# A change to a kernel

A Trainium2 kernel in raw Bass. Each change is traced through the code before it is run; then its result is given, and at the end why.

## The inputs

From the reference program:

~~~python
D_MODEL = 1024
BATCH = 1
SEQ = 2048
DEPTH = 1
CHUNK = 64
HEAD_DIM = 64
RMS_EPS = 1e-6
NEG_INF = -1e30
A_HEADS = 8
A_WIDTH = A_HEADS * HEAD_DIM
A_LEFT_CHUNKS = 8
A_BAND = (A_LEFT_CHUNKS + 1) * CHUNK
REL_CLIP = 256
REL_TABLE = 2 * REL_CLIP + 1
B_Q_HEADS = 8
B_KV_HEADS = 2
B_GROUP = B_Q_HEADS // B_KV_HEADS
B_WIDTH = B_Q_HEADS * HEAD_DIM
B_KV_WIDTH = B_KV_HEADS * HEAD_DIM
B_WINDOW = 128
B_WINDOW_CHUNKS = B_WINDOW // CHUNK
B_BAND = B_WINDOW_CHUNKS * CHUNK
N_BRANCHES = 2
IN_WIDTHS = (A_WIDTH, A_WIDTH, A_WIDTH, A_WIDTH,
             B_WIDTH, B_KV_WIDTH, B_KV_WIDTH, B_WIDTH,
             N_BRANCHES * D_MODEL)
IN_COLS = int(sum(IN_WIDTHS))
IN_SPLITS = [int(v) for v in np.cumsum(IN_WIDTHS)[:-1]]
ATTN_SCALE = HEAD_DIM ** -0.5
kernel_name = "hybrid_chunked_relbias_swa_sink_gated"
_drawn_inputs = setup_inputs
def setup_inputs(seed: int = 0) -> dict:
    key = jax.random.key(seed)
    ks = jax.random.split(key, 10)
    f32 = jnp.float32
    x = jax.random.normal(ks[0], (BATCH, SEQ, D_MODEL), f32)
    g_pre = 1.0 + 0.05 * jax.random.normal(ks[1], (DEPTH, D_MODEL), f32)
    w_in = jax.random.normal(ks[2], (DEPTH, D_MODEL, IN_COLS), f32) * D_MODEL ** -0.5
    rel_bias = 0.1 * jax.random.normal(ks[3], (DEPTH, A_HEADS, REL_TABLE), f32)
    sinks = 0.5 * jax.random.normal(ks[4], (DEPTH, B_Q_HEADS), f32)
    w_branch_a = jax.random.normal(ks[5], (DEPTH, A_WIDTH, D_MODEL), f32) * A_WIDTH ** -0.5
    w_branch_b = jax.random.normal(ks[6], (DEPTH, B_WIDTH, D_MODEL), f32) * B_WIDTH ** -0.5
    w_out = jax.random.normal(ks[7], (DEPTH, D_MODEL, D_MODEL), f32) * D_MODEL ** -0.5
    g_post = 1.0 + 0.05 * jax.random.normal(ks[8], (DEPTH, D_MODEL), f32)
    return {"x": x, "g_pre": g_pre, "w_in": w_in, "rel_bias": rel_bias, "sinks": sinks,
            "w_branch_a": w_branch_a, "w_branch_b": w_branch_b, "w_out": w_out,
            "g_post": g_post}
def setup_inputs(seed=0):
    import zlib
    import numpy as np
    out = dict(_drawn_inputs(seed))
    spreads = {}
    factors = {'rel_bias': 2.778, 'sinks': 4.803}
    for name, (base, spread) in spreads.items():
        noise = np.random.default_rng([zlib.crc32(name.encode()), seed]).standard_normal(out[name].shape)
        drawn = base * np.exp(spread * noise) if base else spread * noise
        out[name] = __import__('jax').numpy.asarray(drawn.astype(out[name].dtype))
    for name, factor in factors.items():
        out[name] = (out[name] * factor).astype(out[name].dtype)
    return out
~~~

## The kernel

This version passes the check below. Parts that the changes do not touch are left out, as marked.

~~~python
from contextlib import ExitStack
import concourse.bass as bass
from concourse import mybir
F32 = mybir.dt.float32
F32R = mybir.dt.float32r
ALU = mybir.AluOpType
ACT = mybir.ActivationFunctionType
AX = mybir.AxisListType
P = 128
D = 1024
KT = D // P
HD = 64
CHUNK = 64
NH = 8
HP = NH // 2
BLK = 512
TT = BLK // P
A_TILES = 5
A_KEYS = A_TILES * P
B_KEYS = 3 * CHUNK
REL = 513
REL_ROW = A_KEYS + P
REL_NEAR = REL_ROW - (A_KEYS - 1 - REL // 2)
EPS = 1e-6
MASKED = -1e30
FAR = 1e33
C_QA, C_KA, C_VA, C_ZA, C_QB, C_KB, C_VB, C_ZB, C_G = 0, 512, 1024, 1536, 2048, 2560, 2688, 2816, 3328
U_VA, U_KB, U_VB, U_KA, U_QA, U_QB, U_ZA, U_ZB, U_G, U_M, U_O, UNITS = 0, 4, 5, 6, 10, 14, 18, 22, 26, 42, 50, 58
T_GROUPS = (C_KA, C_QA, C_QB, C_ZA, C_ZB)
STEPS = TT * HP
BANK_VA = (4, 0, 5, 1)
BANK_KB, BANK_VB = 3, 2
BANK_T = (7, 6)
BANK_H = (4, 5, 6, 7, 0, 1, 2, 3)
BANK_PT = (4, 5)
BANK_Y, BANK_G = 6, 7
def slot_fill(u):
    order = [(U_VA, 0, 1), (U_VA + 2, 1, 1), (U_KB, 0, 1)]
    for u0 in range(U_KA, UNITS, 4):
        n = 2 if U_M <= u0 < U_O else 1
        order += [(u0, 0, n), (u0 + 2, 1, n)]
    count = [0, 0]
    for first, slot, n in order:
        count[slot] += n
        if first <= u < first + 2:
            return slot, count[slot]
    return count
FILLS = slot_fill(UNITS)
def build_block(nc, x, g_pre, w_in, rel_bias, sinks, w_branch_a, w_branch_b, w_out, g_post, out):
    S = x.shape[1]
    NB = S // BLK
    x_v = x.rearrange("a (b t p) d -> a b p t d", p=P, t=TT)[0]
# ... lines 53 to 57 left out
    rel_rows = nc.dram_tensor("rel_rows", (NH, P, REL_ROW), F32, kind="Internal").ap()
    with ExitStack() as ctx:
        def sb(name, shape, dt=F32):
            return ctx.enter_context(nc.sbuf_tensor(name, shape, dt))
        def sem(name):
            return ctx.enter_context(nc.semaphore(name))
        act_hi = sb("act_hi", [P, KT, BLK], F32R)
        act_lo = sb("act_lo", [P, KT, BLK], F32R)
        zx = sb("zx", [P, KT, BLK])
        x_rows = zx[:, :, :].rearrange("p k n -> p (k n)").rearrange("p (t d) -> p t d", t=TT)
        gates_at = -(-nc.sbuf_base // 32) * 32
        gates = sb("gates", [P, 2 * KT, BLK])
        m_parts = nc.alloc_sbuf_tensor_at("m_parts", [P, 2 * KT, BLK], F32R, offset=gates_at)
        q = sb("q", [P, 2 * HP, BLK])
        out_rows = q[:, :, :].rearrange("p k n -> p (k n)").rearrange("p (t d) -> p t d", t=TT)
        k_a = sb("k_a", [P, HP, 2 * BLK])
        v_a = sb("v_a", [P, 2 * TT, NH * HD])
        k_b = sb("k_b", [P, HD + BLK])
# ... lines 76 to 85 left out
        squares = sb("squares", [P, 1024])
# ... lines 87 to 96 left out
        ssx = sb("ssx", [P, TT])
# ... lines 98 to 102 left out
        rstd = sb("rstd", [P, TT])
        ps = ctx.enter_context(nc.psum_tensor("ps", [P, 8, 512], F32))
        scores = [ps[:, 2 * j:2 * j + 2, :].rearrange("p b n -> p (b n)") for j in range(2)]
        hi_r, lo_r = m_parts[:, 0:KT, :], m_parts[:, KT:2 * KT, :]
        def cols(w, slot):
            return w[:, slot, :].rearrange("p (k c) -> p k c", k=KT)
        def rows(w, slot):
            return w[:, slot, :].rearrange("p (k c) -> p k c", k=2)
        def as_f32(ap):
            return ap.bitcast(F32)
        def res_rows(t):
            return (pa[:, 0, :, :].rearrange("p j n -> p (j n)")[:, 0:D],
                    pa[:, 1, :, :].rearrange("p j n -> p (j n)")[:, 0:D],
                    pb[:, :, :, :].rearrange("p a j n -> p (a j n)"), y_rows[:, :])[t]
        def raw_cols(slot, half):
            return w_raw[:, slot, :].rearrange("p (k c) -> p k c", k=KT)[:, :, half * P:half * P + P]
        def raw_unit(u):
            slot, _ = slot_fill(u)
            half = u % 2
            if u < U_KB or u >= U_O:
                return w_raw[:, slot, half * 1024:half * 1024 + 1024]
            return raw_cols(slot, half)
        def part_unit(w, u):
            if u < U_KB or u >= U_O:
                return w[:, u % 2, :]
            return cols(w, u % 2)
        raw_full = [sem("raw_full0"), sem("raw_full1")]
        hi_ready = sem("hi_ready")
        lo_ready = sem("lo_ready")
        unit_done = sem("unit_done")
        x_full = sem("x_full")
        sq_done = sem("sq_done")
        var_x = sem("var_x")
        pow_done = sem("pow_done")
        newton = sem("newton")
        h_ready = sem("h_ready")
        turned = sem("turned")
        hT_hi = sem("hT_hi")
        hT_lo = sem("hT_lo")
# ... lines 142 to 161 left out
        yt_read = sem("yt_read")
        gate_read = sem("gate_read")
        yT_hi = sem("yT_hi")
        yT_lo = sem("yT_lo")
        merge_read = sem("merge_read")
# ... lines 167 to 172 left out
        weighed = sem("weighed")
# ... lines 174 to 176 left out
        ready = {n: sem(f"c_{n}") for n in ("dma", "ident0", "ident", "dist0", "dist1", "rel", "relrow", "relst",
                                            "bias", "mask", "nsink", "mhalf")}
        block = ctx.enter_context(nc.Block())
        @block.sync
        def _(sp):
            def pair(slot, srcs, b, before):
                if before is not None:
                    sp.wait_ge(hi_ready, b * UNITS + before)
                    sp.wait_ge(lo_ready, b * UNITS + before)
                for dst, src in srcs(w_raw[:, slot, :]):
                    sp.dma_start(dst, src).then_inc(raw_full[slot], 16)
            def w_cols(c):
                return lambda raw: [(raw.rearrange("p (k c) -> p k c", k=KT), w_in_v[:, :, c])]
            def w_rows(src, k, c):
                return lambda raw: [(raw.rearrange("p (k c) -> p k c", k=4), src[:, k:k + 4, c:c + 512])]
            def w_branches(c):
                def srcs(raw):
                    v = raw.rearrange("p (k c) -> p k c", k=KT)
                    return [(v[:, 0:4, :], wa_v[:, :, c]), (v[:, 4:8, :], wb_v[:, :, c])]
                return srcs
            def store_rows(b):
                for t in range(TT):
                    sp.wait_ge(added, b * TT + t + 1)
                    sp.dma_start(out_v[b][:, t, :], out_rows[:, t, :]).then_inc(stored, 16)
            def body(b, first, last):
                pair(0, w_rows(w_in_v, 0, C_VA), b, None if first else -2)
                pair(1, w_rows(w_in_v, 4, C_VA), b, None if first else 0)
                if not first:
                    store_rows(b - 1)
                pair(0, w_cols(slice(C_KB, C_KB + 256)), b, U_VA + 2)
                for n, c in enumerate(T_GROUPS):
                    u0 = U_KA + 4 * n
                    pair(0, w_cols(slice(c, c + 256)), b, u0 - 2 if n else U_KA)
                    pair(1, w_cols(slice(c + 256, c + 512)), b, u0 if n else U_KB)
                with sp.Fori(0, 4) as i:
                    bb = b * UNITS + i * 4 + U_G
                    for slot in range(2):
                        sp.wait_ge(hi_ready, bb + (2 * slot - 2))
                        sp.wait_ge(lo_ready, bb + (2 * slot - 2))
                        sp.dma_start(w_raw[:, slot, :].rearrange("p (k c) -> p k c", k=KT),
                                     w_in_v[:, :, bass.ds(i * 512 + (C_G + 256 * slot), 256)]).then_inc(raw_full[slot], 16)
                for u0 in range(U_M, U_O, 4):
                    for slot in range(2):
                        c = 128 * (u0 - U_M + 2 * slot)
                        pair(slot, w_branches(slice(c, c + 256)), b, u0 + 2 * slot - 2)
                    if u0 == U_M and not last:
                        sp.wait_ge(yT_hi, b * KT + KT)
                        sp.wait_ge(yT_lo, b * KT + KT)
                        sp.dma_start(x_rows, x_v[b + 1]).then_inc(x_full, 16)
                for u0 in range(U_O, UNITS, 4):
                    for slot in range(2):
                        if u0 + 2 * slot == UNITS - 2:
                            sp.wait_ge(m_lo, b * KT + KT)
                            sp.wait_ge(m_hi, b * KT + KT)
                            for t in range(TT):
                                sp.dma_start(res_rows(t), x_v[b][:, t, :]).then_inc(res_full, 16)
                        pair(slot, w_rows(w_out_v, 4 * slot, 128 * (u0 - U_O)), b, u0 + 2 * slot - 2)
            sp.dma_start(x_rows, x_v[0]).then_inc(x_full, 16)
            sp.dma_start(pa[0:NH, 0, 0, 0:REL], rel_bias[0]).then_inc(ready["rel"], 16)
            with nc.allow_non_contiguous_dma(reason="1024 words, once"):
                sp.dma_start(gpre[:, :], g_pre[0].rearrange("(k p) -> p k", p=P)).then_inc(ready["dma"], 16)
            sp.dma_start(sink[:, :, :].rearrange("p j i -> p (j i)"), sinks[0:1, :].broadcast_to([P, NH])).then_inc(ready["dma"], 16)
            sp.dma_start(gpost[:, :], g_post[0:1, :].broadcast_to([P, D])).then_inc(ready["dma"], 16)
# ... lines 240 to 246 left out
        def _(pool):
            def guess(sem, count):
                pool.wait_ge(sem, count)
                pool.tensor_tensor(r0[:, :], var[:, :], mhalf[:, :], ALU.pow).then_inc(pow_done, 1)
            def body(b, first, last):
                if not last:
                    guess(var_x, b + 2)
                guess(var_o, b + 1)
# ... lines 255 to 257 left out
            pool.affine_select(out=ident[:, :], in_=ident[:, :], compare_op=ALU.not_equal, fill=1.0, base=0,
                               pattern=[[-1, P]], channel_multiplier=1).then_inc(ready["ident"], 1)
            pool.iota(dist_b[:, :], pattern=[[-1, B_KEYS]], base=CHUNK, channel_multiplier=1,
                      allow_small_or_imprecise_dtypes=True).then_inc(ready["dist0"], 1)
            pool.wait_ge(ready["relrow"], 2)
            pool.dma_start(rel_rows, gates[0:NH, 0:2, :].rearrange("h a n -> h (a n)")[:, 0:REL_ROW]
                           .unsqueeze(1).broadcast_to([NH, P, REL_ROW])).then_inc(ready["relst"], 16)
            pool.wait_ge(ready["relst"], 16)
            pool.dma_start(bias_a[:, :, :], bass.AP(
                tensor=rel_rows.tensor, offset=P - 1,
# ... lines 268 to 270 left out
            for n, (place, value) in enumerate([(bias_a[0:HD, :, A_KEYS - CHUNK:A_KEYS], MASKED),
# ... lines 272 to 274 left out
                if n:
                    pool.wait_ge(ready["mask"], n)
                pool.memset(place, value).then_inc(ready["mask"], 1)
            pool.wait_ge(ready["mask"], 4)
            guess(var_x, 1)
            body(0, True, False)
            with pool.Fori(1, NB - 1) as b:
                body(b, False, False)
            body(NB - 1, False, True)
        @block.scalar
        def _(act):
            def split_hi(b, u, first, loop=0):
                slot, fill = slot_fill(u)
                act.wait_ge(raw_full[slot], b * (16 * FILLS[slot]) + loop * 16 + fill * 16)
                if not (first and u < 2):
                    act.wait_ge(unit_done, b * UNITS + loop * 4 + (u - 1))
                act.activation(part_unit(w_hi, u), raw_unit(u), ACT.Copy).then_inc(hi_ready, 1)
            def x_squares(b, outs):
                act.wait_ge(x_full, b * 16 + 16)
                if outs is not None:
                    act.wait_ge(out_sq, outs)
                for t in range(TT):
                    if t:
                        act.wait_ge(sq_done, b * TT + t)
                    act.activation(squares[:, :], x_rows[:, t, :], ACT.Square, accum_out=ssx[:, t:t + 1])\
                       .then_inc(sq_done, 1)
            def h_high(b):
                for k in range(KT):
                    act.wait_ge(turned, b * KT + k + 1)
                    act.activation(act_hi[:, k, :], ps[:, BANK_H[k], :], ACT.Copy, scale=gpre[:, k:k + 1])\
                       .then_inc(hT_hi, 1)
            def body(b, first, last):
                def exps(t, hp):
                    s = b * STEPS + t * HP + hp
                    par = hp % 2
                    n = t + 1 if first else A_TILES
                    nb = 2 * CHUNK if first and t == 0 else B_KEYS
                    act.wait_ge(nmax_a, s + 1)
                    for j in range(2):
                        act.activation(pa[:, par, j, 0:n * P], pa[:, par, j, 0:n * P], ACT.Exp, bias=nmax[:, j:j + 1],
                                       accum_out=rsum[:, par, j:j + 1]).then_inc(exp_a, 1)
                    act.wait_ge(nmax_b, s + 1)
                    for j in range(2):
                        act.activation(pb[:, par, j, B_KEYS - nb:B_KEYS], pb[:, par, j, B_KEYS - nb:B_KEYS], ACT.Exp,
                                       bias=nmax[:, 2 + j:3 + j], accum_out=rsum[:, par, 2 + j:3 + j]).then_inc(exp_b, 1)
                    act.wait_ge(sink_arg, s + 1)
                    act.activation(esink[:, :], esink[:, :], ACT.Exp).then_inc(exp_sink, 1)
                def step(i):
                    t, hp = divmod(i - 1, HP)
                    s = b * STEPS + i - 1
                    m = min(t + 1 if first else A_TILES, 4) * P
                    for j in range(2):
                        act.wait_ge(turn[j], s + 1)
                        act.activation(pa[:, hp % 2, j, 0:m], ps[:, BANK_PT[j], 0:m], ACT.Copy).then_inc(pt_ready[j], 1)
                    if i < STEPS:
                        exps(*divmod(i, HP))
                    act.wait_ge(unit_done, b * UNITS + (U_G + i))
                    act.activation(gates[:, i - 1, :], ps[:, BANK_G, :], ACT.Tanh, scale=0.5).then_inc(gate_read, 1)
                    split_hi(b, U_G + i + 1, first)
                for u in range(U_G):
                    if U_ZA <= u < U_G:
# ... lines 336 to 340 left out
                        exps(0, 0)
                for i in range(1, STEPS + 1):
                    step(i)
                for k in range(KT):
                    act.wait_ge(yt_read, b * (2 * TT) + 2 * TT)
                    act.activation(act_hi[:, k, :], zx[:, k, :], ACT.Copy).then_inc(yT_hi, 1)
                for c in range(KT):
                    act.wait_ge(m_sum, b * KT + c + 1)
                    act.activation(hi_r[:, c, :], pa[:, c % 2, 0, 0:BLK], ACT.Copy).then_inc(m_hi, 1)
                    split_hi(b, U_M + c + 2, first)
                    if c == 3 and not last:
                        x_squares(b + 1, None if first else b * (2 * TT))
                if not last:
                    h_high(b + 1)
                for u in range(U_O, UNITS):
                    if u + 2 < UNITS:
                        split_hi(b, u + 2, first)
                    elif not last:
                        split_hi(b + 1, u + 2 - UNITS, False)
                    if u == U_O + 3:
                        for t in range(TT):
                            square(b, last, t, 0)
                    if u == U_O + 1 and not last:
# ... lines 364 to 370 left out
            def square(b, last, t, half):
                n = half * TT + t
                act.wait_ge(unit_done, b * UNITS + (U_O + 4 + 4 * half))
                if n >= 2:
                    act.wait_ge(out_sq, b * (2 * TT) + (n - 1))
                else:
                    act.wait_ge(sq_done, b * TT + (TT if last else 2 * TT))
                act.activation(squares[:, 512 * (n % 2):512 * (n % 2) + 512], ps[:, t if half else 4 + t, :], ACT.Square,
                               accum_out=ssq[:, half, t:t + 1]).then_inc(out_sq, 1)
            split_hi(0, 0, True)
            split_hi(0, 1, True)
            x_squares(0, None)
            act.wait_ge(ready["dma"], 48)
            h_high(0)
            body(0, True, False)
            with act.Fori(1, NB - 1) as b:
                body(b, False, False)
            body(NB - 1, False, True)
        @block.vector
        def _(dve):
            def split_lo(b, u, t=0):
                dve.wait_ge(hi_ready, b * UNITS + t * 4 + (u + 1))
                dve.tensor_tensor(part_unit(w_lo, u), raw_unit(u), as_f32(part_unit(w_hi, u)), ALU.subtract)\
                   .then_inc(lo_ready, 1)
            def refine(n):
                dve.wait_ge(pow_done, n + 1)
                dve.tensor_tensor(r1[:, :], r0[:, :], r0[:, :], ALU.mult).then_inc(newton, 1)
                dve.wait_ge(newton, n * 4 + 1)
                dve.tensor_tensor(r1[:, :], r1[:, :], var[:, :], ALU.mult).then_inc(newton, 1)
                dve.wait_ge(newton, n * 4 + 2)
                dve.tensor_scalar(r1[:, :], r1[:, :], -0.5, 1.5, ALU.mult, ALU.add).then_inc(newton, 1)
                dve.wait_ge(newton, n * 4 + 3)
                dve.tensor_tensor(rstd[:, :], r1[:, :], r0[:, :], ALU.mult).then_inc(newton, 1)
                dve.wait_ge(newton, n * 4 + 4)
            def x_norm(b, n):
                dve.wait_ge(sq_done, b * TT + TT)
                dve.tensor_scalar(var[:, :], ssx[:, :], 1.0 / D, EPS, ALU.mult, ALU.add).then_inc(var_x, 1)
                refine(n)
                for t in range(TT):
                    dve.tensor_scalar(x_rows[:, t, :], x_rows[:, t, :], rstd[:, t:t + 1], None, ALU.mult)\
                       .then_inc(h_ready, 1)
            def h_low(b):
                for k in range(KT):
                    dve.wait_ge(hT_hi, b * KT + k + 1)
                    dve.scalar_tensor_tensor(out=act_lo[:, k, :], in0=ps[:, BANK_H[k], :], scalar=gpre[:, k:k + 1],
                                             in1=as_f32(act_hi[:, k, :]), op0=ALU.mult, op1=ALU.subtract)\
                       .then_inc(hT_lo, 1)
            def body(b, first, last):
                def scores_of(t, hp):
                    s = b * STEPS + t * HP + hp
                    par = hp % 2
                    n = t + 1 if first else A_TILES
                    b0 = CHUNK if first and t == 0 else 0
                    dve.wait_ge(qk_done, s + 1)
                    for j in range(2):
                        slope = 2.0 ** (-8.0 / NH * (hp + HP * j + 1))
                        dve.scalar_tensor_tensor(out=pb[:, par, j, b0:B_KEYS], in0=dist_b[:, b0:B_KEYS], scalar=-slope,
                                                 in1=scores[j][:, A_KEYS + b0:A_KEYS + B_KEYS],
                                                 op0=ALU.mult, op1=ALU.add).then_inc(biased_b, 1)
                    for j in range(2):
                        dve.tensor_tensor_reduce(pa[:, par, j, 0:n * P], scores[j][:, 0:n * P],
                                                 bias_a[:, 2 * hp + j, A_KEYS - n * P:A_KEYS], 1.0, -3e38,
                                                 ALU.add, ALU.max, rmax[:, j:j + 1]).then_inc(scores_read, 1)
                    dve.wait_ge(scores_read, s * 2 + 2)
                    dve.tensor_scalar(nmax[:, 0:2], rmax[:, 0:2], -1.0, None, ALU.mult).then_inc(nmax_a, 1)
                    dve.wait_ge(biased_b, s * 2 + 2)
                    dve.tensor_reduce(rmax[:, 2:4], pb[:, par, :, b0:B_KEYS], AX.X, ALU.max).then_inc(max_b, 1)
                    dve.wait_ge(max_b, s + 1)
                    dve.scalar_tensor_tensor(out=nmax[:, 2:4], in0=rmax[:, 2:4], scalar=-1.0, in1=nsink[:, :, hp],
                                             op0=ALU.mult, op1=ALU.min).then_inc(nmax_b, 1)
                    dve.wait_ge(nmax_b, s + 1)
                    dve.tensor_tensor(esink[:, :], sink[:, :, hp], nmax[:, 2:4], ALU.add).then_inc(sink_arg, 1)
# ... lines 443 to 463 left out
                def inverse_of(t, hp):
                    s = b * STEPS + t * HP + hp
                    par = hp % 2
                    dve.wait_ge(exp_sink, s + 1)
                    dve.tensor_tensor(rsum[:, par, 2:4], rsum[:, par, 2:4], esink[:, :], ALU.add).then_inc(sum_b, 1)
                    dve.wait_ge(sum_b, s + 1)
                    dve.reciprocal(rinv[:, :], rsum[:, par, :]).then_inc(inv_ready, 1)
                def gate_y(t):
                    for br in range(2):
                        z_t = zx[:, br * HP:br * HP + HP, t * P:t * P + P]
                        dve.wait_ge(yt_done, b * (2 * TT) + (t * 2 + br + 1))
                        dve.tensor_tensor(z_t, ps[:, BANK_PT[br], :].rearrange("p (k n) -> p k n", k=HP), z_t, ALU.mult)\
                           .then_inc(yt_read, 1)
                for u in range(U_G):
# ... lines 478 to 503 left out
                    elif u >= U_ZA:
                        n = u - U_ZA
                        dve.wait_ge(tanh_done, b * KT + n + 1)
                        dve.scalar_tensor_tensor(out=zx[:, n, :], in0=zx[:, n, :], scalar=1.0, in1=bank,
                                                 op0=ALU.add, op1=ALU.mult).then_inc(proj_read, 1)
                    split_lo(b, u + 2)
                    if u == U_G - 2:
                        scores_of(0, 0)
                    if u == U_VA + 3:
                        dve.wait_ge(unit_done, b * UNITS + u + 1)
                        if not first:
                            dve.wait_ge(shifted, b * 4)
# ... lines 516 to 525 left out
                    split_lo(b, U_G + i + 1)
                for k in range(KT):
                    dve.wait_ge(yT_hi, b * KT + k + 1)
                    dve.tensor_tensor(act_lo[:, k, :], zx[:, k, :], as_f32(act_hi[:, k, :]), ALU.subtract)\
                       .then_inc(yT_lo, 1)
                b_side = pb[:, 0, :, :].rearrange("p j n -> p (j n)")
                for c in range(KT):
                    m = pa[:, c % 2, 0, 0:BLK]
# ... lines 534 to 541 left out
                    split_lo(b, U_M + c + 2)
                    dve.wait_ge(m_hi, b * KT + c + 1)
                    dve.tensor_tensor(lo_r[:, c, :], m, as_f32(hi_r[:, c, :]), ALU.subtract).then_inc(m_lo, 1)
                    if c == 4 and not last:
                        x_norm(b + 1, 2 * b + 1)
                if not last:
                    h_low(b + 1)
                def weigh(t, half):
                    dve.wait_ge(out_sq, b * (2 * TT) + (half * TT + t + 1))
                    dve.tensor_tensor(out_rows[:, t, half * 512:half * 512 + 512], ps[:, t if half else 4 + t, :],
                                      gpost[:, half * 512:half * 512 + 512], ALU.mult).then_inc(weighed, 1)
                for u in range(U_O, UNITS):
                    if u + 2 < UNITS:
                        split_lo(b, u + 2)
                    elif not last:
                        split_lo(b + 1, u + 2 - UNITS)
                    if u == U_O + 3:
                        for t in range(TT):
                            weigh(t, 0)
                for t in range(TT):
# ... lines 562 to 568 left out
                for t in range(TT):
                    dve.scalar_tensor_tensor(out=out_rows[:, t, :], in0=out_rows[:, t, :], scalar=rstd[:, t:t + 1],
                                             in1=res_rows(t), op0=ALU.mult, op1=ALU.add).then_inc(added, 1)
            dve.wait_ge(ready["dma"], 48)
            dve.tensor_scalar(nsink[:, :, :], sink[:, :, :], -1.0, None, ALU.mult).then_inc(ready["nsink"], 1)
            far = REL_ROW - REL_NEAR
            rel_row = gates[0:NH, 0:2, :].rearrange("p a n -> p (a n)")
            dve.wait_ge(ready["rel"], 16)
            dve.tensor_copy(rel_row[:, 0:far], pa[0:NH, 0, 0, REL - 1:REL].broadcast_to([NH, far])).then_inc(ready["relrow"], 1)
            dve.tensor_copy(rel_row[:, far:REL_ROW], pa[0:NH, 0, 0, REL - REL_NEAR:REL][:, ::-1]).then_inc(ready["relrow"], 1)
            dve.wait_ge(ready["dist0"], 1)
            dve.scalar_tensor_tensor(out=dist_b[:, :], in0=dist_b[:, :], scalar=-1.0, in1=dist_b[:, :],
                                     op0=ALU.mult, op1=ALU.max).then_inc(ready["dist1"], 1)
            split_lo(0, 0)
            split_lo(0, 1)
            x_norm(0, 0)
            h_low(0)
            dve.wait_ge(ready["mask"], 4)
            body(0, True, False)
            with dve.Fori(1, NB - 1) as b:
                body(b, False, False)
            body(NB - 1, False, True)
        @block.tensor
        def _(pe):
            def three(out_ap, lhs, rhs, start, stop):
                (lh, ll), (rh, rl) = lhs, rhs
                pe.matmul(out_ap, lh, rh, start=start, stop=False)
                pe.matmul(out_ap, lh, rl, start=False, stop=False)
                return pe.matmul(out_ap, ll, rh, start=False, stop=stop)
            def w_tile(slot, k):
                return cols(w_hi, slot)[:, k, :], cols(w_lo, slot)[:, k, :]
            def w_row(slot, k):
                return rows(w_hi, slot)[:, k, :], rows(w_lo, slot)[:, k, :]
            def a_cols(k):
                return act_hi[:, k, :], act_lo[:, k, :]
            def a_tile(k, t):
                return act_hi[:, k, t * P:t * P + P], act_lo[:, k, t * P:t * P + P]
            def m_tile(k, t):
                return hi_r[:, k, t * P:t * P + P], lo_r[:, k, t * P:t * P + P]
            def turn_h(b, first):
                pe.wait_ge(h_ready, b * TT + TT)
                for k in range(KT):
                    if k == HP and not first:
                        pe.wait_ge(merge_read, b * KT)
                    for t in range(TT):
                        m = pe.transpose(ps[:, BANK_H[k], t * P:t * P + P], x_rows[:, t, k * P:k * P + P], ident[:, :])
                    m.then_inc(turned, 1)
            def body(b, first, last):
                if first:
                    pe.wait_ge(hT_lo, KT)
                for u in range(U_VA, U_KB):
                    pe.wait_ge(lo_ready, b * UNITS + u + 1)
                    for t in range(TT):
                        if u == U_VA and not first:
                            pe.wait_ge(weighed, b * (2 * TT) - 2 * TT + ((BANK_VA[t] + TT) % 8 + 1))
                        for i in range(2):
                            k = 2 * u + i
                            m = three(ps[:, BANK_VA[t], :], a_tile(k, t), w_row(u % 2, i), k == 0, k == KT - 1)
# ... lines 627 to 638 left out
                def column_unit(u, j):
                    pe.wait_ge(lo_ready, u + 1)
                    for k in range(KT):
                        m = three(ps[:, BANK_T[j], :], w_tile(j, k), a_cols(k), k == 0, k == KT - 1)
                    m.then_inc(unit_done, 1)
# ... lines 644 to 647 left out
                def gate_part(hp, ks):
                    for k in ks:
                        m = three(ps[:, BANK_G, :], w_tile(hp % 2, k), a_cols(k), k == 0, k == KT - 1)
                    return m
                def scores_of(t, hp):
                    s = b * STEPS + t * HP + hp
                    n = t + 1 if first else A_TILES
                    k0 = (TT + t - (n - 1)) * P
                    if (t, hp) != (0, 0):
                        pe.wait_ge(scores_read, s * 2)
                    for j in range(2):
                        rows_j = slice(HD * j, HD * j + HD)
                        q_a, q_b = q[rows_j, hp, t * P:t * P + P], q[rows_j, HP + hp, t * P:t * P + P]
                        m1 = min(n, 4) * P
                        pe.matmul(scores[j][:, 0:m1], q_a, k_a[rows_j, hp, k0:k0 + m1], start=True, stop=True)
                        if n == A_TILES:
                            pe.matmul(scores[j][:, 4 * P:5 * P], q_a, k_a[rows_j, hp, k0 + 4 * P:k0 + 5 * P],
                                      start=True, stop=True)
                        b0 = CHUNK if first and t == 0 else 0
                        m = pe.matmul(scores[j][:, A_KEYS + b0:A_KEYS + B_KEYS], q_b,
                                      k_b[rows_j, t * P + b0:t * P + B_KEYS], start=True, stop=True)
                    m.then_inc(qk_done, 1)
                def step(i):
                    t, hp = divmod(i - 1, HP)
                    s = b * STEPS + i - 1
                    par = hp % 2
                    n = t + 1 if first else A_TILES
                    whole = not (first and t == 0)
                    ks = (2, 4, 6, 8, 8) if i < STEPS else (0, 2, 4, 6, 8)
                    if i < STEPS:
                        scores_of(*divmod(i, HP))
                    pe.wait_ge(lo_ready, b * UNITS + (U_G + i))
# ... lines 680 to 724 left out
                        m = pe.matmul(acc, pb[:, par, j, P:2 * P], v_b[:, t, j * HD:j * HD + HD],
                                      start=not whole, stop=True)
                    m.then_inc(pv_done, 1)
                    m = gate_part(hp, range(ks[2], ks[3]))
                    if i < STEPS:
                        m.then_inc(unit_done, 1)
                    if hp == HP - 1:
                        pe.wait_ge(y_ready, s + 1)
                        for br in range(2):
# ... lines 734 to 747 left out
                for c in range(KT):
# ... lines 749 to 751 left out
                    for br in range(2):
                        for i in range(HP):
                            k = br * HP + i
                            if c == 0:
                                pe.wait_ge(yT_lo, b * KT + k + 1)
                            m = three(ps[:, 2 * (c % 2) + br, :], w_tile(c % 2, k), a_cols(k), i == 0, i == HP - 1)
                    m.then_inc(unit_done, 1)
                pe.wait_ge(gate_read, b * STEPS + STEPS)
                if last:
                    pe.wait_ge(merge_read, b * KT + KT)
                else:
                    turn_h(b + 1, False)
                for u in range(U_O, UNITS):
                    half, i0 = (u - U_O) // 4, (u - U_O) % 4
                    pe.wait_ge(lo_ready, b * UNITS + u + 1)
                    if u == U_O:
                        pe.wait_ge(m_lo, b * KT + KT)
                    if i0 == 0 and not last:
                        pe.wait_ge(hT_lo, b * KT + (KT + HP * (half + 1)))
                    for t in range(TT):
                        for i in range(2):
                            k = 2 * i0 + i
                            m = three(ps[:, 4 + t if half == 0 else t, :], m_tile(k, t), w_row(u % 2, i), k == 0, k == KT - 1)
                    m.then_inc(unit_done, 1)
            pe.wait_ge(ready["ident"], 1)
            turn_h(0, True)
            body(0, True, False)
            with pe.Fori(1, NB - 1) as b:
                body(b, False, False)
            body(NB - 1, False, True)
_INS = ["x", "g_pre", "w_in", "rel_bias", "sinks", "w_branch_a", "w_branch_b", "w_out", "g_post"]
def kernel(**inputs):
# ... lines 784 to 789 left out
    for name in _INS:
        a = _np.ascontiguousarray(inputs[name])
        arrays[f"in_{name}"] = a
        args.append(nc.dram_tensor(f"in_{name}", a.shape, _mybir.dt.from_np(a.dtype), kind="ExternalInput").ap())
    shape = tuple(inputs["x"].shape)
    args.append(nc.dram_tensor("out_x", shape, F32, kind="ExternalOutput").ap())
# ... lines 796 to 799 left out
~~~

## The check

Each version is built for the chip and then run in the instruction-level simulator with its race detector on. The run must end, and the outputs must be finite and agree with the reference within bounds. A version can fail by a data race, a semaphore race, a deadlock, NaN or inf, wrong values, a read of memory that it has not written, or a refusal by the build. The simulator fills memory that was never written with NaN and refuses most reads of bytes that still belong to an earlier tile.

## Change 1, to the kernel above

~~~diff
--- before.py
+++ after.py
@@ -28,10 +28,10 @@
 U_VA, U_KB, U_VB, U_KA, U_QA, U_QB, U_ZA, U_ZB, U_G, U_M, U_O, UNITS = 0, 4, 5, 6, 10, 14, 18, 22, 26, 42, 50, 58
 T_GROUPS = (C_KA, C_QA, C_QB, C_ZA, C_ZB)
 STEPS = TT * HP
-BANK_VA = (4, 0, 5, 1)
-BANK_KB, BANK_VB = 3, 2
+BANK_VA = (0, 1, 2, 3)
+BANK_KB, BANK_VB = 4, 5
 BANK_T = (7, 6)
-BANK_H = (4, 5, 6, 7, 0, 1, 2, 3)
+BANK_H = (4, 5, 6, 7) * 2
 BANK_PT = (4, 5)
 BANK_Y, BANK_G = 6, 7
 def slot_fill(u):
@@ -68,7 +68,9 @@
         gates_at = -(-nc.sbuf_base // 32) * 32
         gates = sb("gates", [P, 2 * KT, BLK])
         m_parts = nc.alloc_sbuf_tensor_at("m_parts", [P, 2 * KT, BLK], F32R, offset=gates_at)
+        q_at = -(-nc.sbuf_base // 32) * 32
         q = sb("q", [P, 2 * HP, BLK])
+        y_a = nc.alloc_sbuf_tensor_at("y_a", [P, 2 * HP, BLK], F32R, offset=q_at)
         out_rows = q[:, :, :].rearrange("p k n -> p (k n)").rearrange("p (t d) -> p t d", t=TT)
         k_a = sb("k_a", [P, HP, 2 * BLK])
         v_a = sb("v_a", [P, 2 * TT, NH * HD])
@@ -222,7 +224,8 @@
                     if u0 == U_M and not last:
                         sp.wait_ge(yT_hi, b * KT + KT)
                         sp.wait_ge(yT_lo, b * KT + KT)
-                        sp.dma_start(x_rows, x_v[b + 1]).then_inc(x_full, 16)
+                        for t in range(TT):
+                            sp.dma_start(x_rows[:, t, :], x_v[b + 1][:, t, :]).then_inc(x_full, 16)
                 for u0 in range(U_O, UNITS, 4):
                     for slot in range(2):
                         if u0 + 2 * slot == UNITS - 2:
@@ -231,7 +234,8 @@
                             for t in range(TT):
                                 sp.dma_start(res_rows(t), x_v[b][:, t, :]).then_inc(res_full, 16)
                         pair(slot, w_rows(w_out_v, 4 * slot, 128 * (u0 - U_O)), b, u0 + 2 * slot - 2)
-            sp.dma_start(x_rows, x_v[0]).then_inc(x_full, 16)
+            for t in range(TT):
+                sp.dma_start(x_rows[:, t, :], x_v[0][:, t, :]).then_inc(x_full, 16)
             sp.dma_start(pa[0:NH, 0, 0, 0:REL], rel_bias[0]).then_inc(ready["rel"], 16)
             with nc.allow_non_contiguous_dma(reason="1024 words, once"):
                 sp.dma_start(gpre[:, :], g_pre[0].rearrange("(k p) -> p k", p=P)).then_inc(ready["dma"], 16)
@@ -259,6 +263,7 @@
                                pattern=[[-1, P]], channel_multiplier=1).then_inc(ready["ident"], 1)
             pool.iota(dist_b[:, :], pattern=[[-1, B_KEYS]], base=CHUNK, channel_multiplier=1,
                       allow_small_or_imprecise_dtypes=True).then_inc(ready["dist0"], 1)
+            guess(var_x, 1)
             pool.wait_ge(ready["relrow"], 2)
             pool.dma_start(rel_rows, gates[0:NH, 0:2, :].rearrange("h a n -> h (a n)")[:, 0:REL_ROW]
                            .unsqueeze(1).broadcast_to([NH, P, REL_ROW])).then_inc(ready["relst"], 16)
@@ -276,7 +281,6 @@
                     pool.wait_ge(ready["mask"], n)
                 pool.memset(place, value).then_inc(ready["mask"], 1)
             pool.wait_ge(ready["mask"], 4)
-            guess(var_x, 1)
             body(0, True, False)
             with pool.Fori(1, NB - 1) as b:
                 body(b, False, False)
@@ -289,17 +293,16 @@
                 if not (first and u < 2):
                     act.wait_ge(unit_done, b * UNITS + loop * 4 + (u - 1))
                 act.activation(part_unit(w_hi, u), raw_unit(u), ACT.Copy).then_inc(hi_ready, 1)
-            def x_squares(b, outs):
-                act.wait_ge(x_full, b * 16 + 16)
+            def x_square(b, t, outs):
+                act.wait_ge(x_full, b * (16 * TT) + (16 * t + 16))
                 if outs is not None:
                     act.wait_ge(out_sq, outs)
-                for t in range(TT):
-                    if t:
-                        act.wait_ge(sq_done, b * TT + t)
-                    act.activation(squares[:, :], x_rows[:, t, :], ACT.Square, accum_out=ssx[:, t:t + 1])\
-                       .then_inc(sq_done, 1)
-            def h_high(b):
-                for k in range(KT):
+                if t:
+                    act.wait_ge(sq_done, b * TT + t)
+                act.activation(squares[:, :], x_rows[:, t, :], ACT.Square, accum_out=ssx[:, t:t + 1])\
+                   .then_inc(sq_done, 1)
+            def h_high(b, k):
+                for k in range(k, k + HP):
                     act.wait_ge(turned, b * KT + k + 1)
                     act.activation(act_hi[:, k, :], ps[:, BANK_H[k], :], ACT.Copy, scale=gpre[:, k:k + 1])\
                        .then_inc(hT_hi, 1)
@@ -328,7 +331,15 @@
                         act.activation(pa[:, hp % 2, j, 0:m], ps[:, BANK_PT[j], 0:m], ACT.Copy).then_inc(pt_ready[j], 1)
                     if i < STEPS:
                         exps(*divmod(i, HP))
+                    if i == STEPS:
+                        act.wait_ge(yt_read, b * (2 * TT) + 2 * TT - 1)
+                        for k in range(HP):
+                            act.activation(y_a[:, k, :], zx[:, k, :], ACT.Copy).then_inc(yT_hi, 1)
                     act.wait_ge(unit_done, b * UNITS + (U_G + i))
+                    if i == STEPS:
+                        act.wait_ge(yt_read, b * (2 * TT) + 2 * TT)
+                        for k in range(HP, KT):
+                            act.activation(act_hi[:, k, :], zx[:, k, :], ACT.Copy).then_inc(yT_hi, 1)
                     act.activation(gates[:, i - 1, :], ps[:, BANK_G, :], ACT.Tanh, scale=0.5).then_inc(gate_read, 1)
                     split_hi(b, U_G + i + 1, first)
                 for u in range(U_G):
@@ -341,22 +352,22 @@
                         exps(0, 0)
                 for i in range(1, STEPS + 1):
                     step(i)
-                for k in range(KT):
-                    act.wait_ge(yt_read, b * (2 * TT) + 2 * TT)
-                    act.activation(act_hi[:, k, :], zx[:, k, :], ACT.Copy).then_inc(yT_hi, 1)
                 for c in range(KT):
                     act.wait_ge(m_sum, b * KT + c + 1)
                     act.activation(hi_r[:, c, :], pa[:, c % 2, 0, 0:BLK], ACT.Copy).then_inc(m_hi, 1)
                     split_hi(b, U_M + c + 2, first)
-                    if c == 3 and not last:
-                        x_squares(b + 1, None if first else b * (2 * TT))
-                if not last:
-                    h_high(b + 1)
+                    if 2 <= c < 6 and not last:
+                        x_square(b + 1, c - 2, None if first or c > 2 else b * (2 * TT))
                 for u in range(U_O, UNITS):
                     if u + 2 < UNITS:
                         split_hi(b, u + 2, first)
                     elif not last:
                         split_hi(b + 1, u + 2 - UNITS, False)
+                    if u == U_O and not last:
+                        act.wait_ge(merge_read, b * KT + KT)
+                        h_high(b + 1, 0)
+                    if u == U_O + 1 and not last:
+                        h_high(b + 1, HP)
                     if u == U_O + 3:
                         for t in range(TT):
                             square(b, last, t, 0)
@@ -375,13 +386,15 @@
                     act.wait_ge(out_sq, b * (2 * TT) + (n - 1))
                 else:
                     act.wait_ge(sq_done, b * TT + (TT if last else 2 * TT))
-                act.activation(squares[:, 512 * (n % 2):512 * (n % 2) + 512], ps[:, t if half else 4 + t, :], ACT.Square,
+                act.activation(squares[:, 512 * (n % 2):512 * (n % 2) + 512], ps[:, half * TT + t, :], ACT.Square,
                                accum_out=ssq[:, half, t:t + 1]).then_inc(out_sq, 1)
+            for t in range(TT):
+                x_square(0, t, None)
             split_hi(0, 0, True)
             split_hi(0, 1, True)
-            x_squares(0, None)
             act.wait_ge(ready["dma"], 48)
-            h_high(0)
+            h_high(0, 0)
+            h_high(0, HP)
             body(0, True, False)
             with act.Fori(1, NB - 1) as b:
                 body(b, False, False)
@@ -402,15 +415,14 @@
                 dve.wait_ge(newton, n * 4 + 3)
                 dve.tensor_tensor(rstd[:, :], r1[:, :], r0[:, :], ALU.mult).then_inc(newton, 1)
                 dve.wait_ge(newton, n * 4 + 4)
-            def x_norm(b, n):
+            def x_var(b):
                 dve.wait_ge(sq_done, b * TT + TT)
                 dve.tensor_scalar(var[:, :], ssx[:, :], 1.0 / D, EPS, ALU.mult, ALU.add).then_inc(var_x, 1)
-                refine(n)
-                for t in range(TT):
-                    dve.tensor_scalar(x_rows[:, t, :], x_rows[:, t, :], rstd[:, t:t + 1], None, ALU.mult)\
-                       .then_inc(h_ready, 1)
-            def h_low(b):
-                for k in range(KT):
+            def x_norm(t):
+                dve.tensor_scalar(x_rows[:, t, :], x_rows[:, t, :], rstd[:, t:t + 1], None, ALU.mult)\
+                   .then_inc(h_ready, 1)
+            def h_low(b, k):
+                for k in range(k, k + HP):
                     dve.wait_ge(hT_hi, b * KT + k + 1)
                     dve.scalar_tensor_tensor(out=act_lo[:, k, :], in0=ps[:, BANK_H[k], :], scalar=gpre[:, k:k + 1],
                                              in1=as_f32(act_hi[:, k, :]), op0=ALU.mult, op1=ALU.subtract)\
@@ -508,6 +520,8 @@
                                                  op0=ALU.add, op1=ALU.mult).then_inc(proj_read, 1)
                     split_lo(b, u + 2)
                     if u == U_G - 2:
+                        if first:
+                            dve.wait_ge(ready["mask"], 4)
                         scores_of(0, 0)
                     if u == U_VA + 3:
                         dve.wait_ge(unit_done, b * UNITS + u + 1)
@@ -526,8 +540,8 @@
                     split_lo(b, U_G + i + 1)
                 for k in range(KT):
                     dve.wait_ge(yT_hi, b * KT + k + 1)
-                    dve.tensor_tensor(act_lo[:, k, :], zx[:, k, :], as_f32(act_hi[:, k, :]), ALU.subtract)\
-                       .then_inc(yT_lo, 1)
+                    hi, lo = (y_a[:, k, :], y_a[:, HP + k, :]) if k < HP else (act_hi[:, k, :], act_lo[:, k, :])
+                    dve.tensor_tensor(lo, zx[:, k, :], as_f32(hi), ALU.subtract).then_inc(yT_lo, 1)
                 b_side = pb[:, 0, :, :].rearrange("p j n -> p (j n)")
                 for c in range(KT):
                     m = pa[:, c % 2, 0, 0:BLK]
@@ -542,19 +556,27 @@
                     split_lo(b, U_M + c + 2)
                     dve.wait_ge(m_hi, b * KT + c + 1)
                     dve.tensor_tensor(lo_r[:, c, :], m, as_f32(hi_r[:, c, :]), ALU.subtract).then_inc(m_lo, 1)
-                    if c == 4 and not last:
-                        x_norm(b + 1, 2 * b + 1)
-                if not last:
-                    h_low(b + 1)
+                    if c == 5 and not last:
+                        x_var(b + 1)
+                    if c == 6 and not last:
+                        refine(2 * b + 1)
+                        x_norm(0)
+                        x_norm(1)
                 def weigh(t, half):
                     dve.wait_ge(out_sq, b * (2 * TT) + (half * TT + t + 1))
-                    dve.tensor_tensor(out_rows[:, t, half * 512:half * 512 + 512], ps[:, t if half else 4 + t, :],
+                    dve.tensor_tensor(out_rows[:, t, half * 512:half * 512 + 512], ps[:, half * TT + t, :],
                                       gpost[:, half * 512:half * 512 + 512], ALU.mult).then_inc(weighed, 1)
                 for u in range(U_O, UNITS):
                     if u + 2 < UNITS:
                         split_lo(b, u + 2)
                     elif not last:
                         split_lo(b + 1, u + 2 - UNITS)
+                    if u == U_O and not last:
+                        x_norm(2)
+                        x_norm(3)
+                        h_low(b + 1, 0)
+                    if u == U_O + 1 and not last:
+                        h_low(b + 1, HP)
                     if u == U_O + 3:
                         for t in range(TT):
                             weigh(t, 0)
@@ -569,7 +591,15 @@
                 for t in range(TT):
                     dve.scalar_tensor_tensor(out=out_rows[:, t, :], in0=out_rows[:, t, :], scalar=rstd[:, t:t + 1],
                                              in1=res_rows(t), op0=ALU.mult, op1=ALU.add).then_inc(added, 1)
+            x_var(0)
+            refine(0)
+            for t in range(TT):
+                x_norm(t)
+            split_lo(0, 0)
+            split_lo(0, 1)
             dve.wait_ge(ready["dma"], 48)
+            h_low(0, 0)
+            h_low(0, HP)
             dve.tensor_scalar(nsink[:, :, :], sink[:, :, :], -1.0, None, ALU.mult).then_inc(ready["nsink"], 1)
             far = REL_ROW - REL_NEAR
             rel_row = gates[0:NH, 0:2, :].rearrange("p a n -> p (a n)")
@@ -579,11 +609,6 @@
             dve.wait_ge(ready["dist0"], 1)
             dve.scalar_tensor_tensor(out=dist_b[:, :], in0=dist_b[:, :], scalar=-1.0, in1=dist_b[:, :],
                                      op0=ALU.mult, op1=ALU.max).then_inc(ready["dist1"], 1)
-            split_lo(0, 0)
-            split_lo(0, 1)
-            x_norm(0, 0)
-            h_low(0)
-            dve.wait_ge(ready["mask"], 4)
             body(0, True, False)
             with dve.Fori(1, NB - 1) as b:
                 body(b, False, False)
@@ -601,26 +626,30 @@
                 return rows(w_hi, slot)[:, k, :], rows(w_lo, slot)[:, k, :]
             def a_cols(k):
                 return act_hi[:, k, :], act_lo[:, k, :]
+            def y_cols(k):
+                if k < HP:
+                    return y_a[:, k, :], y_a[:, HP + k, :]
+                return a_cols(k)
             def a_tile(k, t):
                 return act_hi[:, k, t * P:t * P + P], act_lo[:, k, t * P:t * P + P]
             def m_tile(k, t):
                 return hi_r[:, k, t * P:t * P + P], lo_r[:, k, t * P:t * P + P]
-            def turn_h(b, first):
+            def turn_h(b, k):
                 pe.wait_ge(h_ready, b * TT + TT)
-                for k in range(KT):
-                    if k == HP and not first:
-                        pe.wait_ge(merge_read, b * KT)
+                if k:
+                    pe.wait_ge(hT_lo, b * KT + k)
+                for k in range(k, k + HP):
                     for t in range(TT):
                         m = pe.transpose(ps[:, BANK_H[k], t * P:t * P + P], x_rows[:, t, k * P:k * P + P], ident[:, :])
                     m.then_inc(turned, 1)
             def body(b, first, last):
-                if first:
-                    pe.wait_ge(hT_lo, KT)
+                if not first:
+                    pe.wait_ge(weighed, b * (2 * TT) - TT)
                 for u in range(U_VA, U_KB):
                     pe.wait_ge(lo_ready, b * UNITS + u + 1)
+                    if first:
+                        pe.wait_ge(hT_lo, 2 * u + 2)
                     for t in range(TT):
-                        if u == U_VA and not first:
-                            pe.wait_ge(weighed, b * (2 * TT) - 2 * TT + ((BANK_VA[t] + TT) % 8 + 1))
                         for i in range(2):
                             k = 2 * u + i
                             m = three(ps[:, BANK_VA[t], :], a_tile(k, t), w_row(u % 2, i), k == 0, k == KT - 1)
@@ -673,7 +702,7 @@
                     par = hp % 2
                     n = t + 1 if first else A_TILES
                     whole = not (first and t == 0)
-                    ks = (2, 4, 6, 8, 8) if i < STEPS else (0, 2, 4, 6, 8)
+                    ks = (2, 4, 6, 8, 8) if i < STEPS else (0, 2, 4, 4, 8)
                     if i < STEPS:
                         scores_of(*divmod(i, HP))
                     pe.wait_ge(lo_ready, b * UNITS + (U_G + i))
@@ -725,9 +754,8 @@
                         m = pe.matmul(acc, pb[:, par, j, P:2 * P], v_b[:, t, j * HD:j * HD + HD],
                                       start=not whole, stop=True)
                     m.then_inc(pv_done, 1)
-                    m = gate_part(hp, range(ks[2], ks[3]))
                     if i < STEPS:
-                        m.then_inc(unit_done, 1)
+                        gate_part(hp, range(ks[2], ks[3])).then_inc(unit_done, 1)
                     if hp == HP - 1:
                         pe.wait_ge(y_ready, s + 1)
                         for br in range(2):
@@ -754,27 +782,29 @@
                             k = br * HP + i
                             if c == 0:
                                 pe.wait_ge(yT_lo, b * KT + k + 1)
-                            m = three(ps[:, 2 * (c % 2) + br, :], w_tile(c % 2, k), a_cols(k), i == 0, i == HP - 1)
+                            m = three(ps[:, 2 * (c % 2) + br, :], w_tile(c % 2, k), y_cols(k), i == 0, i == HP - 1)
                     m.then_inc(unit_done, 1)
-                pe.wait_ge(gate_read, b * STEPS + STEPS)
-                if last:
-                    pe.wait_ge(merge_read, b * KT + KT)
-                else:
-                    turn_h(b + 1, False)
+                pe.wait_ge(merge_read, b * KT + KT)
                 for u in range(U_O, UNITS):
                     half, i0 = (u - U_O) // 4, (u - U_O) % 4
                     pe.wait_ge(lo_ready, b * UNITS + u + 1)
                     if u == U_O:
                         pe.wait_ge(m_lo, b * KT + KT)
-                    if i0 == 0 and not last:
-                        pe.wait_ge(hT_lo, b * KT + (KT + HP * (half + 1)))
+                    if u == U_O + 4 and not last:
+                        pe.wait_ge(hT_lo, b * KT + 2 * KT)
                     for t in range(TT):
                         for i in range(2):
                             k = 2 * i0 + i
-                            m = three(ps[:, 4 + t if half == 0 else t, :], m_tile(k, t), w_row(u % 2, i), k == 0, k == KT - 1)
+                            m = three(ps[:, half * TT + t, :], m_tile(k, t), w_row(u % 2, i), k == 0, k == KT - 1)
                     m.then_inc(unit_done, 1)
+                    if u == U_O + 1 and not last:
+                        pe.wait_ge(gate_read, b * STEPS + STEPS)
+                        turn_h(b + 1, 0)
+                    if u == U_O + 2 and not last:
+                        turn_h(b + 1, HP)
             pe.wait_ge(ready["ident"], 1)
-            turn_h(0, True)
+            turn_h(0, 0)
+            turn_h(0, HP)
             body(0, True, False)
             with pe.Fori(1, NB - 1) as b:
                 body(b, False, False)
~~~

### Trace

1. The hunks, in order:
   - Bank constants: V_A projection to 0-3, K_B to 4, V_B to 5, turned h to 4-7 twice.
   - `y_a`: an F32R alias of `q`, [P, 8, 512].
   - sync: the x load becomes four row DMAs, in block 0 and in the body, on `x_full`.
   - pool: `guess(var_x, 1)` moves before the relrow wait.
   - scalar: `x_square` per t; `h_high` in halves; y copies move into `step(16)`, k<4 to `y_a`; `square` reads bank `half*TT+t`.
   - vector: `x_var`/`x_norm` split, `h_low` in halves, mask wait moved, setup reordered.
   - tensor: `y_cols`, `turn_h` in halves inside the U_O loop, new waits on `weighed`, `hT_lo`, `merge_read`; last-step `ks` changed.

2. Banks across a block. Output half 0 now uses 0-3 and half 1 uses 4-7. Merges write `2 * (c % 2) + br`, which is 0-3, and `pe.wait_ge(merge_read, b * KT + KT)` precedes U_O. Turned h enters 4-7 after `gate_read` reaches 16 for the block, so bank 7's gate use and bank 6's y use are over. The earlier users of 4 and 5 (BANK_PT) were read before the merge, through `yt_read`, then `yT_hi`, then `yT_lo`. Half 1 begins behind `hT_lo >= b*8+16`, which follows the last `h_low` read, itself after the `h_high` read. Second-half turning waits `hT_lo >= (b+1)*8+4` before reusing 4-7. These orders hold.

3. V_A of the next block: `weighed >= b*8 - 4`. For b=1 that is 4, so all of half 0 (banks 0-3) has been read by `weigh`; `weigh` follows `out_sq`, so `square` is finished too. K_B and V_B now sit in 4 and 5, which half 1 used. Their waits fall in the left-out part of `body`, so that order is not decided here.

4. Could the new U_O order deadlock? For a middle block: ACT at u=50 does `split_hi(52)`, needing `unit_done` 51 in block terms, which is unit 50. PE finishes 50 and 51 (their parts were made at c=6 and c=7) and then turns the first half, needing `h_ready` for four rows. DVE at u=50 does `split_lo(52)`, then `x_norm(2)`, `x_norm(3)`, then `h_low`. PE's turn fires `turned`, ACT does `h_high`, DVE does `h_low`. PE then runs unit 52, whose lo part exists, and turns the second half. ACT at u=51 does `split_hi(53)` after unit 51, then the second `h_high`. No cycle.

5. x statistics: ACT does `x_square(b+1, c-2)` at c=2..5; DVE waits `sq_done` in `x_var` at c=5, after its own `m_lo` for c=5. ACT at c=5 needs `split_hi(U_M+7)`, i.e. unit U_M+5 complete, which precedes that `m_sum`. PE needs nothing from DVE's later c. Pool answers `var_x` before `var_o`, the order of DVE's refines. No cycle.

6. Setup: DVE's `x_var(0)` needs only ACT's squares; the pool `guess(var_x, 1)` now precedes the relrow wait, and DVE makes relrow after `h_low(0, HP)`. PE's turn needs `ident`, incremented before that guess. The read of `mhalf` by the moved guess has its writer in left-out lines. `bias_a` is first read in `scores_of(0, 0)`, behind the mask wait, for the first block. `dist_b` comes from Pool and DVE setup before the body, and its order with that read is across several waited instructions, the mask wait among them.

7. `y_a` over `q`: same byte size, 8*512*4 = 16384 per partition, offset computed as for `m_parts`. First writes in `step(16)` wait `yt_read >= b*8+7`. That follows y's transposes after the final probability step, so the score matmuls that read `q` are complete. `y_a` k<4 is written by ACT, its lo half at index 4+k by DVE after `yT_hi`; PE reads after `yT_lo >= b*8+k+1`. `out_rows`, the other view, is written by `weigh` only after `out_sq`, after unit U_O+3, which follows the merges. `act_hi` k>=4 is written after `unit_done >= U_G+16`, hence after the last gate matmul; `act_lo` follows through `yT_hi`. The later `h_high` writes sit behind `merge_read` 8.

8. Last gate unit: `ks = (0, 2, 4, 4, 8)`; the call with `range(4, 4)` would leave `m` unbound, but it is guarded by `if i < STEPS`. The remaining range 4..8 is in left-out lines of `step`; `gate_part(hp, range(ks[3], ks[4]))` there would complete it, but it is not printed.

9. x load. Sync issues, with no wait between them:
   `for t in range(TT): sp.dma_start(x_rows[:, t, :], x_v[0][:, t, :]).then_inc(x_full, 16)`
   and ACT waits `act.wait_ge(x_full, b * (16 * TT) + (16 * t + 16))`, so 16, 32, 48, 64 in block 0. Is the value 16 proof that row group 0 landed? The Trainium skill's DMA page says each of up to 16 engines posts its own +1 as it finishes, completion is not FIFO per issuing engine, and two in-flight DMAs sharing one semaphore can let an earlier threshold pass on the later one's increments. Each transfer spans 128 partitions, so k is 16. Suppose engines 0-7 have finished both t=0 and t=1 while 8-15 have finished neither: `x_full` is 16, and ACT reads `x_rows[:, 0, :]` on partitions 64-127 before the data arrives.

10. Does anything else order them? In block 0 `x_square(0, 0, None)` has no other wait, and it is ACT's first work. Sync's next instructions are more DMAs. So the wait for 16 can be met by different increments. The same holds in block b+1: values (b+1)*64+16 upward, with the four DMAs again back to back behind `yT_hi` and `yT_lo`. Only the last wait, for 64 per block, covers all four.

11. Comparison with the removed code: one DMA and one wait of `b * 16 + 16`, which names a full count. Other printed multi-DMA semaphores also wait for totals: `ready["dma"]` for 48, and the two-part `w_branches` pair, whose fill counts add n=2 together before a wait. Those in-flight groups have no intermediate wait, unlike `x_full`. The waits on `res_full` are not printed.

12. Weighing: banks, deadlock order and aliases close on printed waits, apart from the left-out K_B wait and final gate part. The partial waits on `x_full` are met first, at the first ACT instruction, and do not depend on values. The data race of ACT reading an unlanded row is the consequence; the ambiguous wait is the cause and is likely named first. If the detector takes same-queue DMAs as completing in order, the version would pass on what is printed. The forecast is a semaphore race on `x_full`.

Verdict before the run: it fails with a semaphore race (chance of passing: 24 in 100).

### Result

The version failed with a semaphore race.

~~~text
SemaphoreRace: Activation (I-567) waits for semaphore $105 x_full >= 16, which can be met by SP (I-54) (incremented it to 16) and also by SP (I-57) (incremented it to 64): on hardware the wait may pass after either.
~~~

## Trying a fix

Steps 9 and 10 found it: Activation's wait `x_full >= 16` (I-567) can be met by SP's I-54 or I-57, because four unordered row DMAs share `$105`. Each row needs its own semaphore, in the body's load too, which keeps the per-row squares.

~~~diff
--- before.py
+++ after.py
@@ -133,5 +133,5 @@
         lo_ready = sem("lo_ready")
         unit_done = sem("unit_done")
-        x_full = sem("x_full")
+        x_full = [sem(f"x_full{t}") for t in range(TT)]
         sq_done = sem("sq_done")
         var_x = sem("var_x")
@@ -226,5 +226,5 @@
                         sp.wait_ge(yT_lo, b * KT + KT)
                         for t in range(TT):
-                            sp.dma_start(x_rows[:, t, :], x_v[b + 1][:, t, :]).then_inc(x_full, 16)
+                            sp.dma_start(x_rows[:, t, :], x_v[b + 1][:, t, :]).then_inc(x_full[t], 16)
                 for u0 in range(U_O, UNITS, 4):
                     for slot in range(2):
@@ -236,5 +236,5 @@
                         pair(slot, w_rows(w_out_v, 4 * slot, 128 * (u0 - U_O)), b, u0 + 2 * slot - 2)
             for t in range(TT):
-                sp.dma_start(x_rows[:, t, :], x_v[0][:, t, :]).then_inc(x_full, 16)
+                sp.dma_start(x_rows[:, t, :], x_v[0][:, t, :]).then_inc(x_full[t], 16)
             sp.dma_start(pa[0:NH, 0, 0, 0:REL], rel_bias[0]).then_inc(ready["rel"], 16)
             with nc.allow_non_contiguous_dma(reason="1024 words, once"):
@@ -295,5 +295,5 @@
                 act.activation(part_unit(w_hi, u), raw_unit(u), ACT.Copy).then_inc(hi_ready, 1)
             def x_square(b, t, outs):
-                act.wait_ge(x_full, b * (16 * TT) + (16 * t + 16))
+                act.wait_ge(x_full[t], b * 16 + 16)
                 if outs is not None:
                     act.wait_ge(out_sq, outs)
~~~

Each semaphore now has one DMA per block, and the next block's DMA is issued behind `yT_hi`, which Activation raises after its wait on that row, so `b * 16 + 16` has one meaning. Three more semaphores are needed, and a left-out use of `x_full` would break. The larger risk is a hidden fault at the K_B and V_B banks, whose waits are left out; the other printed orders close, so a pass is likelier. Chance of passing: 80 in 100.

The patched version passed the check.

The run confirms that with `x_full[t]` raised by one DMA per block, no wait is ambiguous and no second fault shows in the check; the patched version was not run on a chip. The patch cures the fault and adds no order between the loads: the split loads and per-row squares stay, at the price of three more semaphores. The waits on `res_full`, also raised by four DMAs, are not printed.

## Why change 1 failed

The deciding rule is on the Trainium skill's DMA page: the engines of a DMA post their increments separately, so two DMAs in flight on one semaphore can fill a threshold before the earlier one has landed. Before the change one `x_rows` DMA per block met one full-count wait. A chip would be harmed too, since ACT could square stale rows; the skill page records stale reads of this kind on trn2, though this kernel was not run there.

The trace in hindsight. The forecast before the first run was right. Steps 9 and 10 decided it and hold: four increments in flight, partial thresholds, and no other wait before `x_square(0, 0, None)`.

Step 3 rests on left-out lines for the K_B and V_B waits, step 8 for the last gate part, step 6 for the writer of `mhalf`, and step 7 in part for the y transposes. The patched version keeps all of those lines, so its pass settles them for the check only. Step 12's doubt, whether same-queue DMAs are taken as completing in order, is settled by the message: they are not.

To carry over. When one DMA is split into several that are in flight together, check whether any wait takes a partial total of their shared semaphore; the DMAs that such a wait counts need a semaphore that no other DMA in flight with them raises, or the other DMAs must be issued only after that wait. A wait for the full total of all of them needs neither.
